# Two dense transformer layers, a second mixer and a 32-expert mixture

A Trainium2 kernel in Tile, and a series of changes to it. Each change is traced through the code, then its result is given.

A `Stream` loads weight units, splits them into high and low parts and hands one to each `get()`; each `get()` advances `st.step` and, before it returns, runs the work that `later` queued on `PRE` and `POST` and that has come due. In `moe`, `hidden` multiplies gathered tokens on TensorE into an `h` bank of PSUM and ScalarE copies that bank to `hs`. `folded` turns two `hs` tiles into `pf`, the activation fills `act[e]`, and `outputs` multiplies `act[e]` into `po`, which ScalarE copies to `osb`. `Group.weights` builds `wdup` products, `turn` transposes them into `self.w`, and `combine` accumulates `osb` through `self.w` into four `y` banks. The loop has `4 * NE + 5` trips, so `outputs` works five trips behind `hidden`; Tile orders engines and slots by the tiles touched.

## The inputs

The reference program's inputs, by name, type and shape:

~~~text
x: float32 [1, 256, 1024]
g_ffn1: float32 [2, 1024]
w_ffn1_gate: float32 [2, 1024, 2816]
w_ffn1_up: float32 [2, 1024, 2816]
w_ffn1_down: float32 [2, 2816, 1024]
g_mix: float32 [2, 1024]
w_in: float32 [2, 1024, 3712]
w_gate: float32 [2, 1024, 3072]
b_gate: float32 [2, 3072]
w_br_a: float32 [2, 1024, 1024]
w_br_b: float32 [2, 128, 1024]
w_br_c: float32 [2, 512, 1024]
w_out: float32 [2, 1024, 1024]
lam_q1: float32 [2, 64]
lam_k1: float32 [2, 64]
lam_q2: float32 [2, 64]
lam_k2: float32 [2, 64]
subln_g: float32 [2, 128]
rel_bias: float32 [32, 10]
g_ffn2: float32 [2, 1024]
w_ffn2_gate: float32 [2, 1024, 2816]
w_ffn2_up: float32 [2, 1024, 2816]
w_ffn2_down: float32 [2, 2816, 1024]
g_final: float32 [1024]
c_2: float32 [1, 1024]
w_ada_2: float32 [1, 1024, 6144]
b_ada_2: float32 [1, 6144]
norm1_w_2: float32 [1, 1024]
w_in_2: float32 [1, 1024, 8208]
gla_gate_w_2: float32 [1, 16, 512]
gla_gate_b_2: float32 [1, 512]
gla_norm_w_2: float32 [1, 256]
w_o_moba_2: float32 [1, 1024, 1024]
w_o_gla_2: float32 [1, 1024, 1024]
b_merge_2: float32 [1, 2048]
w_out_2: float32 [1, 1024, 1024]
norm2_w_2: float32 [1, 1024]
w_router_2: float32 [1, 1024, 32]
b_router_2: float32 [1, 32]
w_exp_in_2: float32 [1, 32, 1024, 2048]
b_exp_in_2: float32 [1, 32, 2048]
w_exp_out_2: float32 [1, 32, 1024, 1024]
b_exp_out_2: float32 [1, 32, 1024]
final_norm_w_2: float32 [1024]
~~~

## The kernel

This version passes the check below. Parts that the changes do not touch are left out, as marked.

~~~python
import math
import numpy as np
import concourse.bacc as bacc
import concourse.bass as bass
import concourse.tile as tile
from concourse import mybir
from concourse.bass_utils import run_bass_kernel_spmd
FT = mybir.dt.float32
FR = mybir.dt.float32r
BF = mybir.dt.bfloat16
I32 = mybir.dt.int32
AF = mybir.ActivationFunctionType
OP = mybir.AluOpType
AX = mybir.AxisListType
PSUM = bass.MemoryType.PSUM
S, D, L = 256, 1024, 2
DFF = 2816
NE, SL = 32, 64
NEG = -1e30
RAW, HL = 3, 5
OUT_ORDER = [*range(4 * NE - 3), 4 * NE - 2, 4 * NE - 3, 4 * NE - 1]
HALVES, WHOLE, DIRECT = range(3)
KIND_IN, KIND_OUT = HALVES, (HALVES, HALVES, HALVES, HALVES)
GLA_LEVELS = [1, 2, 4, 8, 16, 32, 64]
def ks(w, lo, hi, c0, c1):
    return [(w, k, c0, c1) for k in range(lo, hi)]
def first_interleaved(w, blocks):
    return [ks(w, 4 * h, 4 * h + 4, a, b) for h in range(2) for a, b in blocks]
# ... lines 29 to 40 left out
def halves(w, a, b):
    return [ks(w, 0, 4, a, b), ks(w, 4, 8, a, b)]
def groups(w, starts):
    return [[(w, k, c, c + 128) for c in starts[i:i + 2] for k in range(8)] for i in range(0, len(starts), 2)]
# ... lines 45 to 71 left out
def dense_chunks():
    out = []
    for l in range(L):
        out += ffn_chunks(*(("w_ffn1_" + s, l) for s in ("gate", "up", "down")))
        out += mixer_chunks(l)
        out += ffn_chunks(*(("w_ffn2_" + s, l) for s in ("gate", "up", "down")))
    return out + second_chunks()
def width(chunk):
    return sum(c1 - c0 for _, _, c0, c1 in chunk)
# ... lines 81 to 125 left out
def cols(v):
    v = np.asarray(v)
    return np.ascontiguousarray(np.moveaxis(v.reshape(*v.shape[:-1], -1, 128), -1, 0))
# ... lines 129 to 166 left out
def build(tc, I, out):
    nc = tc.nc
    I = {k[2:]: v for k, v in I.items()}
    V, A, T, G, SP = nc.vector, nc.scalar, nc.tensor, nc.gpsimd, nc.sync
    def pool(name, bufs, **kw):
        return tc.tile_pool(name=name, bufs=bufs, reuse_waits="tile", **kw)
    def bcast_row(ap, n, off=0):
        return bass.AP(tensor=ap.tensor, offset=ap.offset + off, ap=[[0, 128], [1, n]])
    def rep(ap, n, axis):
        dims = [list(d) for d in ap.ap]
        dims.insert(axis, [0, n])
        return bass.AP(tensor=ap.tensor, offset=ap.offset, ap=dims)
    opened = {}
    def enter(name, bufs, **kw):
        p = pool(name, bufs, **kw)
        opened[name] = p
        return p.__enter__()
    def leave(*names):
        for n in names:
            opened.pop(n).__exit__(None, None, None)
    con = enter("con", 1)
    head = con.tile([128, 176], FT, name="head")
    SP.dma_start(head, I["head"])
    ident, gains = head[:, :128], head[:, 128:].rearrange("p (a b) -> p a b", a=6)
    x = con.tile([128, 2, D], FT, name="x")
    def load_x(a, b):
        SP.dma_start(x[:, :, a:b], I["x"][:, :, a:b])
    load_x(0, 256)
    ones = con.tile([128, 128], FT, name="ones")
    V.memset(ones, 1.0)
    mhalf = con.tile([128, 8], FT, name="mhalf")
    V.memset(mhalf, -0.5)
    warm = con.tile([128, 8], FT, name="warm")
# ... lines 200 to 204 left out
    class Stream:
# ... lines 206 to 215 left out
        def place(self):
            p, tag = self.raw.pop(0)
            r = p.tile([128, 2048], FT, name="raw", tag=tag)
            self.T[self.d] = (p, tag)
            return r
# ... lines 221 to 233 left out
        def done(self, i):
            del self.R[i]
            p = self.T.pop(i)
            if p not in self.once:
                self.raw.append(p)
                self.load()
        def part(self, name):
            p, tag = self.hl.pop(0)
            self.hl.append((p, tag))
            return p.tile([128, 2048], FR, name=name, tag=tag)
        def convert(self):
# ... lines 245 to 260 left out
            if kind == WHOLE or h:
                self.done(i)
        def more(self, p, tags, once=False):
            for tag in tags:
                if once:
                    self.once.add((p, tag))
                self.raw.insert(0, (p, tag))
                self.load()
        def due(self, q):
            now = [f for n, f in q if n <= self.step]
            q[:] = [(n, f) for n, f in q if n > self.step]
            for f in now:
                f()
        def later(self, q, n, f):
            q.append((self.step + n, f))
        def start(self):
            self.load(2)
            load_x(512, D)
            for _ in range(RAW - 1):
                self.load()
        def fill(self):
            def parts(n):
                return {HALVES: 1, WHOLE: 2, DIRECT: 0}[self.units[n][2]]
            while self.c < len(self.units) and \
                    sum(parts(n) for n in range(self.u, self.c + 1)) <= len(self.hl):
                if self.units[self.c][0] >= self.d:
                    break
                self.convert()
        def get(self):
            if self.u and self.units[self.u - 1][2] == DIRECT:
                self.done(self.units[self.u - 1][0])
            self.step += 1 if self.units[self.u][2] == HALVES else 2
            self.due(self.pre)
            if not self.hold:
                self.fill()
            self.due(self.post)
            if self.u % 2 == 0:
                if self.steps:
                    self.steps.step()
            elif self.side:
                next(self.side, None)
            self.u += 1
            return self.C.pop(self.u - 1)
    def get():
        return st.get()
    def split(hi, lo, src, scale=None):
        if scale is None:
            A.activation(hi, src, AF.Copy)
            V.tensor_tensor(lo, src, hi, OP.subtract)
        else:
            A.activation(hi, src, AF.Copy, scale=scale)
            V.scalar_tensor_tensor(lo, src, scale, hi, op0=OP.mult, op1=OP.subtract)
    def prod(ps, xh, xl, wh, wl, start, stop_):
        T.matmul(ps, lhsT=xh, rhs=wh, start=start, stop=False)
        T.matmul(ps, lhsT=xh, rhs=wl, start=False, stop=False)
        T.matmul(ps, lhsT=xl, rhs=wh, start=False, stop=stop_)
    def mm_tok(ps, X, klist, w, last, mid=None):
        n = len(klist) // 2
        for h in range(2):
# ... lines 320 to 325 left out
            if mid and h == 0:
                mid()
    def wide(p, X, lo=0, hi=8):
        wh, wl = get()
        for i, k in enumerate(range(lo, hi)):
            w = slice(128 * i, 128 * i + 128)
            prod(p, wh[:, w], wl[:, w], X[0][:, k], X[1][:, k], k == 0, k == 7)
    def rms_power(o, ss, scale, eps):
        V.tensor_scalar(o, ss, scale, eps, op0=OP.mult, op1=OP.add)
        n = o.shape[-1]
        G.tensor_tensor(o, o, mhalf[:, :n], op=OP.pow)
# ... lines 337 to 363 left out
    def bank(name="mm"):
        return psA.tile([128, 512], FT, name=name, tag="mm")
    def tbank(name="tp"):
        return psT.tile([128, 512], FT, name=name, tag="tp")
    def two(tile_, k):
        return tile_[:, k:k + 2].rearrange("p a b -> p (a b)")
    def chunk4(h):
        return range(4 * h, 4 * h + 4)
    ada = {"cols": con.tile([128, 2, 8], FT, name="ada_cols")}
    def side_steps():
        oh = ad1.tile([32, 512], FT, name="tb_oh", tag="acc")
        G.dma_start(oh, I["onehot"])
        rb = ad1.tile([32, 10], FT, name="tb_rb")
        G.dma_start(rb, I["rel_bias"])
        dm = ad1.tile([10, 512], FT, name="tb_dm", tag="row")
        G.dma_start(dm, I["dil_mask"])
        c = ad1.tile([128, 8], FT, name="ada_c")
        G.dma_start(c, I["c"])
        bc = ad1.tile([128, 2, 8], FT, name="ada_bc")
# ... lines 383 to 392 left out
        def load(i):
            if i < 96:
                s, k = divmod(i, 8)
                tiles[i] = adp.tile([128, 512], FT, name="ada_w")
                G.dma_start(tiles[i], I["ada"][s // 2, k][:, 512 * (s % 2):512 * (s % 2) + 512])
# ... lines 398 to 401 left out
        for s in range(12):
            acc = ad1.tile([128, 512], FT, name="ada_acc", tag="acc")
# ... lines 404 to 418 left out
            else:
                row = ad1.tile([1, 512], FT, name="ada_row", tag="row")
# ... lines 421 to 426 left out
    def new_xt():
        return (xtp[0].tile([128, 8, S], FR, name="xth"), xtp[0].tile([128, 8, S], FR, name="xtl"))
    def turned(src, k, n=2):
        p = tbank()
        for i in range(n):
            for t in range(2):
                T.transpose(p[:, 256 * i + 128 * t:256 * i + 128 * t + 128],
                            src[:, t, 128 * (k + i):128 * (k + i) + 128], ident)
        return p
# ... lines 436 to 446 left out
    def sumsq(ss, src, half):
        for t in range(2):
            junk = jk.tile([128, 512], BF, name="junk")
            A.activation(junk, src[:, t, 512 * half:512 * half + 512], AF.Square,
                         accum_out=ss[:, 2 * half + t:2 * half + t + 1])
    def rms_of(ss, eps, name="rstd", pre=None):
        r = sm.tile([128, 2], FT, name=name)
        V.tensor_tensor(r, ss[:, 0:2], ss[:, 2:4], OP.add)
        if pre is not None:
            for _ in range(2):
                V.tensor_tensor(r, r, pre, OP.mult)
        rms_power(r, r, 1.0 / D, eps)
        return r
    class Norm:
        def __init__(self, gcol):
            self.g = gcol
            self.X = new_xt()
            self.ss = sm.tile([128, 4], FT, name="ss")
        def half(self, h, squares=True):
            make_xt(self.X, x, h, self.g, None if squares else st.convert)
            self.done = squares
            if squares:
                sumsq(self.ss, x, h)
        def rest(self):
            if not self.done:
                sumsq(self.ss, x, 0)
            self.half(1)
            self.r = rms_of(self.ss, 1e-6)
    def ffn(norm, following):
        X = norm.X
        with pool("ffn", 1) as fp, pool("ffw", 2) as fw:
            hT = (fp.tile([128, 22, S], FR, name="hth"), fp.tile([128, 22, S], FR, name="htl"))
            pend = None
            def turn(j, w, h):
                for c in range(0, w // 128, 2):
                    p = turned(h, c)
                    split(two(hT[0], 4 * j + c), two(hT[1], 4 * j + c), p)
            for j in range(6):
                w = 512 if j < 5 else 256
                pg = [bank("g") for _ in range(2)]
                s = fw.tile([128, 2, 512], FT, name="s")
                def silu():
                    for t in range(2):
                        A.activation(s[:, t, :w], pg[t][:, :w], AF.Silu, scale=norm.r[:, t:t + 1])
                def step(ps, lo, n):
                    mm_tok(ps, X, range(lo, lo + n), w, 7)
                if j == 0:
# ... lines 494 to 514 left out
                h = fw.tile([128, 2, 512], FT, name="h")
# ... lines 516 to 542 left out
        def __init__(self, units):
            self.todo, self.live = list(units), []
        def step(self):
            if self.todo:
                self.live.append(self.todo.pop(0))
            for u in list(self.live):
                if next(u, "end") == "end":
                    self.live.remove(u)
            return bool(self.todo or self.live)
        def finish(self):
            while self.step():
                pass
            st.steps = None
    def mixer(l, norm, next_gain):
        X = norm.X
        lam_init = 0.8 - 0.6 * math.exp(-0.3 * l)
        mp = enter("mx", 1)
        qk = mp.tile([128, 14, S], FT, name="qk")
        bias_t = mp.tile([128, 4096], FT, name="bias", tag="bm")
# ... lines 562 to 564 left out
        yaT = (mp.tile([128, 8, S], FR, name="yah"), mp.tile([128, 8, S], FR, name="yal"))
        rb = mp.tile([128, S], FT, name="rbc")
        lv = mp.tile([128, 4, 64], FT, name="lam_v")
        G.dma_start(lv, bass.AP(tensor=I["lam"].tensor, offset=I["lam"].offset + 256 * l,
                                ap=[[0, 128], [64, 4], [1, 64]]))
        sg = mp.tile([128, 1], FT, name="subln")
# ... lines 571 to 573 left out
        dsr = fo.tile([128, 2, 256], FT, name="dft_s")
        G.dma_start(dsr, I["dft_seq"])
        dcr = fo.tile([128, 256], FT, name="dft_c")
        G.dma_start(dcr, I["dft_ch"])
        ds_ = (fo.tile([128, 2, 256], FR, name="dsh"), fo.tile([128, 2, 256], FR, name="dsl"))
        dc_ = (fo.tile([128, 256], FR, name="dch"), fo.tile([128, 256], FR, name="dcl"))
        ain = (fo.tile([128, 2, D], FR, name="ah"), fo.tile([128, 2, D], FR, name="al"))
        def after_first():
            norm.rest()
            dg = mp.tile([128, 2, 128], FT, name="diag")
            for t in range(2):
                V.tensor_scalar(dg[:, t], ident, norm.r[:, t:t + 1], None, op0=OP.mult)
            return dg
        def row_rstd(dg):
            p = tbank()
            for t in range(2):
                T.matmul(p[:, 128 * t:128 * t + 128], lhsT=ones, rhs=dg[:, t], start=True, stop=True)
            A.activation(rb, p[:, :S], AF.Copy)
# ... lines 592 to 605 left out
        def fourier_a(g2):
# ... lines 607 to 612 left out
            r = (fw.tile([128, 2, 256], FR, name="frh"), fw.tile([128, 2, 256], FR, name="frl"))
            split(two(r[0], 0), two(r[1], 0), p)
            return r
        def fourier_b(g2, r):
# ... lines 617 to 620 left out
            sn = fo.tile([128, 2, 127], FT, name="fsn")
            A.activation(sn, psn[:, :, 1:128], AF.Copy)
            y = fo.tile([128, 2, 256], FT, name="fy")
# ... lines 624 to 647 left out
        vc = vp.tile([128, 2, 512], FT, name="vc")
        vb = vp.tile([128, 2, 384], FT, name="vb")
        ybT = (vp.tile([128, 1, S], FR, name="ybh"), vp.tile([128, 1, S], FR, name="ybl"))
        ycT = (vp.tile([128, 4, S], FR, name="ych"), vp.tile([128, 4, S], FR, name="ycl"))
        ybn = vp.tile([128, 2, 128], FT, name="ybn")
        z = vp.tile([128, 2, 2 * D + 512], FT, name="z")
        lam = vp.tile([128, 4], FT, name="lam")
        lp = a1.tile([128, 2, 64], FT, name="lamp", tag="pT")
# ... lines 656 to 661 left out
        def dil_unit(s, qt):
# ... lines 663 to 665 left out
            lo = aw.tile([128, 3, 256], FT, name="dlog", tag="lo")
# ... lines 667 to 672 left out
            mx = stp.tile([128, 4], FT, name="dmx")
# ... lines 674 to 678 left out
            pT = a1.tile([128, 6, 128], FT, name="dpT", tag="pT")
# ... lines 680 to 693 left out
        def diff_unit(h, qt):
# ... lines 695 to 700 left out
            lo = aw.tile([128, 2, 256], FT, name="flog", tag="lo")
            for m in range(2):
                V.tensor_tensor(lo[:, m], p[m][:, :256], bias[:, 6 + h, c], OP.add)
            f = stp.tile([128, 8], FT, name="fst")
# ... lines 705 to 708 left out
            if h == 0:
                yct[qt] = [vp.tile([128, 4], FT, name=f"frc{qt}"), vp.tile([128, 4], FT, name=f"fss{qt}")]
# ... lines 711 to 718 left out
            aT = a1.tile([128, 2, 128], FT, name="faT", tag="pT")
            A.activation(aT.rearrange("p a b -> p (a b)"), pt[:, :256], AF.Copy)
            yield
            if h == 0:
                yct[qt].append(vp.tile([128, 4, 128], FT, name="fon"))
# ... lines 724 to 729 left out
            junk = jk.tile([128, 512], BF, name="junk")
# ... lines 731 to 741 left out
        def fin_b():
            yield
            yield
            yield
            p = turned(ybn, 0, 1)
            split(ybT[0][:, 0], ybT[1][:, 0], p[:, :S])
# ... lines 748 to 756 left out
        def gate(j, dst):
            bg = zb.tile([128, 512], FT, name="bg")
            G.dma_start(bg, bcast_row(I["b_gate"], 512, 3072 * l + 512 * j))
            ps = [bank("z") for _ in range(2)]
            for h in range(2):
                mm_tok(ps, X, chunk4(h), 512, 7)
            for t in range(2):
                V.scalar_tensor_tensor(dst[:, t], ps[t], norm.r[:, t:t + 1], bg, op0=OP.mult, op1=OP.add)
        def zs(i):
            return z[:, :, 512 * i:512 * i + 512]
# ... lines 767 to 769 left out
        def sigmoid(i):
            A.activation(zs(i), zs(i), AF.Sigmoid)
        sigmoid(2)
        M_t = mp.tile([128, 2, 8, S], FR, name="mrg", tag="bm")
        M = (M_t[:, 0], M_t[:, 1])
        m = mp.tile([128, 2, D], FT, name="m", tag="qk")
        def gated(ps, zz, n, first):
            for t in range(2):
                mm = m[:, t, 512 * n:512 * n + 512]
                if first:
                    V.tensor_tensor(mm, ps[t], zz[:, t], OP.mult)
                else:
                    V.tensor_tensor(zz[:, t], ps[t], zz[:, t], OP.mult)
                    V.tensor_tensor(mm, mm, zz[:, t], OP.add)
# ... lines 784 to 820 left out
    class FinalNorm:
        def __init__(self):
            self.gg = gg = enter("gg", 1, side="right")
            self.gex = gg.tile([128, 12, 128], FR, name="gex")
            self.gmask = gg.tile([128, 7, 128], I32, name="gmask")
            self.gwt = gg.tile([17, 512], FT, name="gwt")
            p = enter("sec", 1, side="right")
            self.gf = p.tile([128, D], FT, name="gf")
            n1 = p.tile([128, 8], FT, name="n1")
            gxr = p.tile([128, 12, 128], FT, name="gxr")
# ... lines 831 to 834 left out
            self.xg = p.tile([128, 2, D], FT, name="xg")
            self.ss = p.tile([128, 4], FT, name="ssx")
            self.sg = p.tile([128, 4], FT, name="ssg")
            self.A1 = p.tile([128, 8], FT, name="A1")
        def half(self, h):
            sl = slice(512 * h, 512 * h + 512)
            for t in range(2):
                V.tensor_tensor(self.xg[:, t, sl], x[:, t, sl], self.gf[:, sl], OP.mult)
            sumsq(self.ss, x, h)
            sumsq(self.sg, self.xg, h)
            if h == 0:
                V.tensor_copy(self.gex, self.gxr)
# ... lines 847 to 857 left out
    def second_mixer(norm):
# ... lines 859 to 861 left out
        MB = enter("moba", 1)
# ... lines 863 to 865 left out
        xs = MB.tile([128, 2, D], FT, name="xs", tag="kT")
        X = new_xt()
        lw = MB.tile([128, 8, S], FT, name="lw", tag="mv")
# ... lines 869 to 882 left out
        qT = MB.tile([128, 8, S], FT, name="mqT")
        rope = MB.tile([128, 2, 2, 16], FT, name="rope")
        G.dma_start(rope, I["rope"])
        causal = MB.tile([128, 128], FT, name="causal")
# ... lines 887 to 889 left out
        def rotate(ps, dst, n):
            nat = nt.tile([128, 2, 512], FT, name="nat")
            for t in range(2):
                A.activation(nat[:, t], ps[t], AF.Copy)
            for t in range(2):
# ... lines 895 to 897 left out
                w = nt.tile([128, 4, 4, 16], FT, name="ropew")
# ... lines 899 to 904 left out
            pend.append((nat, dst, n))
        def turn():
            while pend:
                nat, dst, n = pend.pop(0)
                for c in (0, 2):
                    p = turned(nat, c)
                    A.activation(two(dst, 4 * n + c), p, AF.Copy)
# ... lines 912 to 921 left out
        oa = MB.tile([128, 2, D], FT, name="oa", tag="oa")
        kT = MB.tile([128, 8, S], FT, name="mkT", tag="kT")
        mv = MB.tile([128, 2, D], FT, name="mv", tag="mv")
        mw = enter("mobaw", 3)
        sc = 128 ** -0.5
        def moba_unit(h):
# ... lines 928 to 930 left out
            e = mw.tile([128, 384], FT, name="me")
# ... lines 932 to 934 left out
            f = stp.tile([128, 8], FT, name="mf")
# ... lines 936 to 946 left out
            pT = mw.tile([128, 3, 128], FT, name="mpT")
# ... lines 948 to 972 left out
        QK = p2.tile([128, 4, 2, S], FT, name="gqk", tag="r0")
        gv = p2.tile([128, 2, D], FT, name="gv", tag="r1")
        lg = (gg.tile([128, 2, 512], FR, name="lgh"), gg.tile([128, 2, 512], FR, name="lgl"))
        gl = gg.tile([17, S], FT, name="gl")
# ... lines 977 to 989 left out
        def forget():
            mn = lsw.tile([128, 2, 512], FT, name="lsmin")
            ab = lsw.tile([128, 2, 512], FT, name="lsabs")
# ... lines 993 to 1004 left out
        oaT = (p2.tile([128, 8, S], FR, name="oah", tag="r2"), p2.tile([128, 8, S], FR, name="oal", tag="r3"))
# ... lines 1006 to 1018 left out
        GP = enter("gla", 1)
        gw = enter("glaw", 2)
        ob = GP.tile([128, 2, D], FT, name="ob")
        gr = GP.tile([128, 2, D], FT, name="gr")
        z = GP.tile([128, 2, 2 * D], FT, name="z2")
        obs = GP.tile([128, 8], FT, name="obs")
        nw = GP.tile([128, 256], FT, name="gnw")
        G.dma_start(nw, bcast_row(I["gla_norm"], 256))
        cross = {}
        def gla_unit(h, t):
            tok = slice(128 * t, 128 * t + 128)
            E = gw.tile([128, 8, 128], FT, name="gE")
# ... lines 1031 to 1044 left out
            if t == 0:
                cross[h] = GP.tile([128, 128], FT, name="gcr")
                V.tensor_copy(cross[h], E[:, 7])
            yield
            Sc = gw.tile([128, 2, 128], FT, name="gS")
# ... lines 1050 to 1069 left out
            junk = jk.tile([128, 512], BF, name="junk")
# ... lines 1071 to 1073 left out
        for j in range(6):
# ... lines 1075 to 1080 left out
            else:
                bg = zb.tile([128, 512], FT, name="bg")
# ... lines 1083 to 1098 left out
        obT = (p2.tile([128, 8, S], FR, name="obh", tag="r0"), p2.tile([128, 8, S], FR, name="obl", tag="r1"))
        M = new_xt()
# ... lines 1101 to 1150 left out
    class Router:
        def __init__(self):
# ... lines 1153 to 1156 left out
            def load(p, name, src, shape):
                t = p.tile(shape, FT, name=name)
                G.dma_start(t, src)
                return t
# ... lines 1161 to 1166 left out
            self.b2 = rt.tile([128, 8], FT, name="b2")
# ... lines 1168 to 1174 left out
            self.h2 = (ep.tile([128, 2, D], FR, name="h2h"), ep.tile([128, 2, D], FR, name="h2l"))
            self.wgt = ep.tile([128, 2, NE], FT, name="wgt")
            self.pos = ep.tile([128, 2, NE], FT, name="pos")
            self.wT = ep.tile([NE, 2, 128], FT, name="wgtT")
            self.most = ep.tile([1, 2], I32, name="most")
            self.lgt = bp.tile([128, 2, NE], FT, name="lgt")
            self.sel = bp.tile([128, 2, NE], FT, name="sel")
            self.m8 = bp.tile([128, 2, 8], FT, name="m8")
            self.nm = bp.tile([128, 2], FT, name="nm")
            self.den = bp.tile([128, 4], FT, name="den")
            self.oh = bp.tile([128, 2, 256], FR, name="oh0")
            self.ss = sm.tile([128, 4], FT, name="ss")
        def prepare(self):
            A2, self.wb = self.A2, self.n2[:, :8 * NE].rearrange("p (a b) -> p a b", a=8)
            V.scalar_tensor_tensor(A2, A2, 1.0, self.n2, op0=OP.add, op1=OP.mult)
            V.tensor_tensor(self.wb, self.wr, rep(self.b2, NE, 2), OP.mult)
            self.gA = self.n2
        def bias(self):
            p = tbank()
            for k in range(8):
                T.matmul(p[:, :NE], lhsT=ones, rhs=self.wb[:, k], start=k == 0, stop=k == 7)
            V.tensor_tensor(self.br, p[:, :NE], self.br, OP.add)
        def place(self, xa, hT, hn):
            self.xa, self.hn = xa, hn
            self.hT = hT.rearrange("p a (b c) -> p (a b) c", c=S)
            V.tensor_tensor(self.gA, self.g1, self.A2, OP.mult)
            for t in range(2):
                V.tensor_tensor(xa[:, t], x[:, t], self.A2, OP.mult)
        def squares(self, n):
            sumsq(self.ss, x, n)
            if n:
                self.r = rms_of(self.ss, 1e-5)
        def turn(self, n):
            if n:
                self.p = [bank("logits") for _ in range(2)]
                self.partial(0)
            for t in range(2):
                p = tbank()
                for i in range(4):
                    T.transpose(p[:, 128 * i:128 * i + 128],
                                self.xa[:, t, 512 * n + 128 * i:512 * n + 128 * i + 128], ident)
                A.activation(self.hT[:, 4 * n:4 * n + 4, 128 * t:128 * t + 128],
                             p.rearrange("p (a b) -> p a b", a=4), AF.Copy)
            if n:
                self.partial(1)
        def partial(self, n):
            for t in range(2):
                for k in range(4 * n, 4 * n + 4):
                    T.matmul(self.p[t][:, :NE], lhsT=self.hT[:, k, 128 * t:128 * t + 128], rhs=self.wr[:, k],
                             start=k == 0, stop=k == 7)
        def choose(self):
            lgt, sel, m8, pos, den, h2, hn = self.lgt, self.sel, self.m8, self.pos, self.den, self.h2, self.hn
            def normed(n):
                sl = slice(512 * n, 512 * n + 512)
                A.activation(hn[:, 1, sl], self.xa[:, 1, sl], AF.Copy, scale=self.r[:, 1:2])
                G.tensor_tensor(hn[:, 1, sl], hn[:, 1, sl], self.B2[:, sl], OP.add)
                V.scalar_tensor_tensor(hn[:, 0, sl], self.xa[:, 0, sl], self.r[:, 0:1], self.B2[:, sl],
                                       op0=OP.mult, op1=OP.add)
                for t in range(2):
                    A.activation(h2[0][:, t, sl], hn[:, t, sl], AF.Copy)
            def rest(n):
                sl = slice(512 * n, 512 * n + 512)
                for t in range(2):
                    V.tensor_tensor(h2[1][:, t, sl], hn[:, t, sl], h2[0][:, t, sl], OP.subtract)
            for t in range(2):
                V.scalar_tensor_tensor(lgt[:, t], self.p[t][:, :NE], self.r[:, t:t + 1], self.br,
                                       op0=OP.mult, op1=OP.add)
            normed(0)
            for t in range(2):
                V.max(m8[:, t], lgt[:, t])
            V.tensor_scalar(self.nm, m8[:, :, 0], -1.0, None, op0=OP.mult)
            V.memset(m8[:, :, 4:8], 3.0e38)
# ... lines 1247 to 1249 left out
            p = tbank()
            T.matmul(p[:, 0:2 * NE], lhsT=self.before, rhs=sel.rearrange("p a b -> p (a b)"), start=True, stop=False)
            T.matmul(p[:, NE:2 * NE], lhsT=ones, rhs=sel[:, 0], start=False, stop=True)
            rest(0)
            normed(1)
            V.scalar_tensor_tensor(pos, p[:, :2 * NE].rearrange("p (a b) -> p a b", a=2), 1.0, sel,
                                   op0=OP.add, op1=OP.mult)
            V.tensor_scalar(pos, pos, -1.0, None, op0=OP.add)
            self.places(0, self.oh)
            rest(1)
            p = tbank()
            for t in range(2):
                T.matmul(p[:, 0:NE], lhsT=ones, rhs=sel[:, t], start=t == 0, stop=t == 1)
            V.tensor_reduce(den[0:1, 0:1], p[0:1, 0:NE], axis=AX.X, op=OP.max)
            V.tensor_copy(self.most[:, 0:1], den[0:1, 0:1])
            st.fill()
        def places(self, g, oh):
            for t in range(2):
                V.tensor_tensor(oh[:, t].rearrange("p (a b) -> p a b", a=4),
                                rep(self.pos[:, t, 4 * g:4 * g + 4], SL, 2), rep(self.slots, 4, 1), OP.is_equal)
        def weigh(self):
            wgt, den = self.wgt, self.den
            for t in range(2):
                A.activation(wgt[:, t], self.lgt[:, t], AF.Exp, bias=self.nm[:, t:t + 1])
            V.tensor_tensor(wgt, wgt, self.sel, OP.mult)
            V.tensor_reduce(den[:, 0:2], wgt, axis=AX.X, op=OP.add)
            V.reciprocal(den[:, 2:4], den[:, 0:2])
            V.tensor_tensor(wgt, wgt, rep(den[:, 2:4], NE, 2), OP.mult)
            G.dma_start(poswgt[0], self.pos)
            G.dma_start(poswgt[1], wgt)
    def moe(router):
        pos, wgt, h2, slots, fold, ebias = (getattr(router, n) for n in ("pos", "wgt", "h2", "slots", "fold", "ebias"))
        w2 = enter("ew2", 2)
        w1 = enter("ew1", 1)
        actp = enter("act", 3)
        leave("rt", "psT", "psA")
        ypp = enter("psY", 1, space=PSUM)
        php = enter("psH", 2, space=PSUM)
        pop = enter("psO", 1, space=PSUM)
        pfp = enter("psF", 1, space=PSUM)
        def hbank(name):
            return php.tile([128, 512], FT, name=name, tag="h")
        y = [[ypp.tile([128, 512], FT, name=f"y{t}{n}") for n in range(2)] for t in range(2)]
        xgp = enter("xg", 1)
        PRE, POST, later = st.pre, st.post, st.later
        class Group:
            def __init__(self, g):
                self.g = g
                self.oh = w2.tile([128, 2, 256], FR, name="oh") if g else router.oh
                p, tags = ((xgp, ("xga", "xgb")), (xtp[0], ("xth", "xtl")))[g % 2]
                self.x = [p.tile([128, 4, 4, 2, SL], FR, name="xgt", tag=tag) for tag in tags]
                self.w = w2.tile([128, 4, 2, 128], FT, name="ohw")
                self.todo = [lambda k=k: later(PRE, 1, self.gather(k)) for k in range(8 if g else 0)] + \
                            [lambda e=e: self.weights(e) for e in (0, 2)]
                if g:
                    router.places(g, self.oh)
            def gather(self, k, p=None):
                p = hbank("gat") if p is None else p
                for i in range(2):
                    for t in range(2):
                        T.matmul(p[:, 256 * i:256 * i + 256], lhsT=h2[i][:, t, 128 * k:128 * k + 128],
                                 rhs=self.oh[:, t], start=t == 0, stop=t == 1)
                return lambda: A.activation(self.x[k // 4][:, k % 4].rearrange("p e c s -> p c e s"),
                                            p.rearrange("p (c e s) -> p c e s", c=2, e=4), AF.Copy)
            def pair(self, k):
                for f in [self.gather(i, y[i % 4 // 2][i % 2]) for i in (k, k + 1)]:
                    f()
            def weights(self, e):
                ds_ = []
                for t in range(2):
                    d = w2.tile([128, 2, 2, SL], FT, name="wdup")
                    oh = self.oh[:, t].bitcast(FT)
                    for i in range(2):
                        n = 4 * self.g + e + i
                        A.activation(d[:, i], rep(oh[:, SL * (e + i):SL * (e + i + 1)], 2, 1), AF.Copy,
                                     scale=wgt[:, t, n:n + 1])
                    ds_.append(d)
                def turn():
                    p = hbank("wts")
                    for t in range(2):
                        for i in range(2):
                            T.transpose(p[:, 256 * i + 128 * t:256 * i + 128 * t + 128],
                                        ds_[t][:, i].rearrange("p a b -> p (a b)"), ident)
                    later(PRE, 1, lambda: A.activation(self.w[:, e:e + 2].rearrange("p a b c -> p (a b c)"), p,
                                                       AF.Copy))
                later(POST, 4, turn)
            def step(self):
                if self.todo:
                    self.todo.pop(0)()
        def flush():
            while PRE or POST:
                st.step += 1
                st.due(PRE)
                st.due(POST)
        grp = {0: Group(0)}
        for k in (0, 2):
            grp[0].pair(k)
        act, osb = {}, {}
        def combine(e, n, t):
            T.matmul(y[t][n], lhsT=grp[e // 4].w[:, e % 4, t], rhs=osb[e, n], start=e == 0, stop=e == NE - 1)
        unit = {}
        def weigh(ps, x, k, start, stop_):
            n = k % 4
            if n == 0 or n == 2 and unit["kind"] == HALVES:
                unit["kind"] = st.units[st.u][2]
                unit["w"] = get()
            wh, wl = unit["w"]
            if unit["kind"] == HALVES:
                n %= 2
            sl = slice(512 * n, 512 * n + 512)
            x = x.rearrange("p c s -> p (c s)")
            if unit["kind"] == DIRECT:
                T.matmul(ps, lhsT=x.bitcast(FT), rhs=wh[:, sl], start=start, stop=stop_)
            else:
                T.matmul(ps, lhsT=x, rhs=wh[:, sl], start=start, stop=False)
                T.matmul(ps, lhsT=x, rhs=wl[:, sl], start=False, stop=stop_)
        def hidden(e, j):
            X = grp[e // 4].x
            ph = hbank("hid")
            for k in range(8):
                if e + j == 0 and k in (2, 4):
                    grp[0].pair(k + 2)
                weigh(ph, X[k // 4][:, k % 4, e % 4], k, k == 0, k == 7)
            hs = w2.tile([128, 512], FT, name="hs")
            later(PRE, 1, lambda: A.activation(hs, ph, AF.Copy))
            hss[j % 2] = hs
            if j % 2:
                later(POST, 3 if e < NE - 1 or j < 3 else 2, lambda e=e, j=j, h=dict(hss): folded(e, j // 2, h))
        hss, vs = {}, {}
        def folded(e, hf, hss):
            pf = pfp.tile([128, 2, 4, SL], FT, name="pf")
            for j in range(2):
                for c in range(4):
                    T.matmul(pf[:, c // 2, 2 * j + c % 2], lhsT=hss[j][:, 128 * c:128 * c + 128], rhs=fold,
                             start=True, stop=True)
            if hf == 0:
                vs[0] = w1.tile([128, 2, 8, SL], FT, name="v")
            v = vs[0]
            b = ebias[:, e, 8 * hf:8 * hf + 8].rearrange("p (a b) -> p a b", a=2)
            V.tensor_tensor(v[:, :, 4 * hf:4 * hf + 4], pf, rep(b, SL, 3), OP.add)
            if e == NE - 1:
                activate(e, 4 * hf, 4 * hf + 4, 3 - hf)
            elif hf:
                activate(e, 0, 8, 3 if e else 2)
        def activate(e, lo_, hi_, d):
            glu, lin = vs[0][:, 0, lo_:hi_], vs[0][:, 1, lo_:hi_]
            V.tensor_scalar(glu, glu, 7.0, None, op0=OP.min)
            V.tensor_scalar(lin, lin, 7.0, -7.0, op0=OP.min, op1=OP.max)
            V.scalar_tensor_tensor(lin, lin, 1.0, glu, op0=OP.add, op1=OP.mult)
            sg = w1.tile([128, hi_ - lo_, SL], FT, name="sg", tag="sg")
            hi, lo = (act[e][:, lo_:hi_, i] for i in range(2))
            later(PRE, d, lambda: A.activation(sg, glu, AF.Sigmoid, scale=1.702))
            later(POST, d, lambda: V.tensor_tensor(lin, lin, sg, OP.mult))
            later(PRE, 2 * d, lambda: A.activation(hi, lin, AF.Copy))
            later(POST, 2 * d, lambda: V.tensor_tensor(lo, lin, hi, OP.subtract))
        pos_ = {}
        def outputs(e, j):
            n, kh = divmod(j, 2)
            if kh == 0:
                pos_[n] = pop.tile([128, 512], FT, name="po") if e < NE - 1 or n == 0 else hbank("po")
            po = pos_[n]
            for k in range(4 * kh, 4 * kh + 4):
                weigh(po, act[e][:, k], k, k == 0, k == 7)
            if kh:
                osb[e, n] = w2.tile([128, 512], FT, name="osb")
                if e < NE - 1:
                    later(PRE, 1, lambda: A.activation(osb[e, n], po, AF.Copy))
                    if n:
                        later(POST, 3, lambda: [combine(e, m, t) for m in range(2) for t in range(2)])
                else:
                    A.activation(osb[e, n], po, AF.Copy)
        def bias_part():
            p = hbank("wT")
            for t in range(2):
                T.transpose(p[:NE, 128 * t:128 * t + 128], wgt[:, t], ident)
            later(PRE, 1, lambda: A.activation(router.wT.rearrange("p a b -> p (a b)"), p[:NE, :256], AF.Copy))
        def bias_sum(t):
            for n in range(2):
                T.matmul(y[t][n], lhsT=router.wT[:, t], rhs=router.bo[:, 512 * n:512 * n + 512], start=False, stop=False)
        fin = []
        ss = sm.tile([128, 4], FT, name="ss")
        def gated_sum(t):
            for n in range(2):
                sl = slice(512 * n, 512 * n + 512)
                tmp = w2.tile([128, 512], FT, name="osb")
                V.tensor_tensor(tmp, y[t][n], fin[0][:, sl], OP.mult)
                V.tensor_tensor(x[:, t, sl], x[:, t, sl], tmp, OP.add)
                squares(n, t)
        def squares(n, t):
            junk = jk.tile([128, 512], BF, name="junk")
            A.activation(junk, x[:, t, 512 * n:512 * n + 512], AF.Square, accum_out=ss[:, 2 * n + t:2 * n + t + 1])
        for q in range(4 * NE + 5):
            e, j = divmod(q, 4)
            if q == 1:
                router.weigh()
            if q == 17:
                later(POST, 1, bias_part)
            if q in (20, 22):
                later(POST, 1, lambda: bias_sum(q // 2 - 10))
            if q == 12:
                count = nc.values_load(router.most[:, 0:1], min_val=0, max_val=S,
                                       skip_runtime_bounds_check_because="a count of at most S tokens")
            if q == 26:
                leave("bp")
                fp = enter("fin", 1, side="right")
                for src in (bcast_row(mods, D, 3 * D), bcast_row(I["final_norm"], D)):
                    fin.append(fp.tile([128, D], FT, name=f"fin{len(fin)}"))
                    G.dma_start(fin[-1], src)
            if e < NE:
                if j == 0:
                    act[e] = actp.tile([128, 8, 2, SL], FR, name="act")
# ... lines 1461 to 1463 left out
            if q in (2, 3):
                grp[0].step()
            g = e // 4 + 1
            if e % 4 >= 1 and g < NE // 4:
                grp[g].step()
            elif e % 4 == 0 and j == 3 and g < NE // 4:
                grp[g] = Group(g)
        flush()
        for t in range(2):
            for n in range(2):
                combine(NE - 1, n, t)
        for t in range(2):
            gated_sum(t)
        leave("xg", "act", "ew1", "ew2", "xt", "p2")
        leave("psF", "psO", "psH", "psY")
        yp = enter("yout", 1)
        ys = yp.tile([128, 2, D], FT, name="ys")
# ... lines 1481 to 1483 left out
        def final():
            for t in range(2):
                r = sm.tile([128, 1], FT, name="rfin")
                V.tensor_tensor(r, ss[:, t:t + 1], ss[:, 2 + t:3 + t], OP.add)
                rms_power(r, r, 1.0 / D, 1e-5)
                if t:
                    V.tensor_tensor(ys[:, t], x[:, t], fin[1], OP.mult)
                    A.activation(ys[:, t], ys[:, t], AF.Copy, scale=r)
                else:
                    V.scalar_tensor_tensor(ys[:, t], x[:, t], r, fin[1], op0=OP.mult, op1=OP.mult)
        final()
        with tc.If(count > SL):
# ... lines 1496 to 1499 left out
            final()
        leave("psR", "rest1", "rest")
        SP.dma_start(out[:, 0], ys[:, 0])
        A.dma_start(out[:, 1], ys[:, 1])
    def rest(e, fp, f1, pp, h2, slots, g2):
        one = bass.ds(e, 1)
        def bk(name):
            return pp.tile([128, 512], FT, name=name, tag="r")
        def weights(src):
            w = fp.tile([128, 2048], FT, name="rw")
            SP.dma_start(w, src.rearrange("a p n -> (a p) n"))
            return w
        pw = f1.tile([128, 2, 2], FT, name="rpw")
# ... lines 1513 to 1515 left out
        eb = f1.tile([128, 16], FT, name="reb")
        SP.dma_start(eb, I["exp_bias"][:, one].rearrange("p a n -> p (a n)"))
        for b in range(1, S // SL):
            ohf = f1.tile([128, 2, SL], FT, name="rohf")
            oh = f1.tile([128, 2, SL], FR, name="roh")
            pt = bk("rt")
            for t in range(2):
                V.tensor_scalar(ohf[:, t], slots, float(SL * b), pw[:, 0, t:t + 1], op0=OP.add, op1=OP.is_equal)
                V.tensor_copy(oh[:, t], ohf[:, t])
                V.tensor_scalar(ohf[:, t], ohf[:, t], pw[:, 1, t:t + 1], None, op0=OP.mult)
                T.transpose(pt[:SL, 128 * t:128 * t + 128], ohf[:, t], ident)
            wt = f1.tile([SL, 2, 128], FT, name="rwt")
            V.tensor_copy(wt.rearrange("p a b -> p (a b)"), pt[:SL, :256])
            xg = f1.tile([128, 8, SL], FT, name="rxg")
            for k in range(8):
                p = bk("rx")
                for i in range(2):
                    for t in range(2):
                        T.matmul(p[:, :SL], lhsT=h2[i][:, t, 128 * k:128 * k + 128], rhs=oh[:, t],
                                 start=i + t == 0, stop=i + t == 2)
                V.tensor_copy(xg[:, k], p[:, :SL])
            ac = f1.tile([128, 8, SL], FT, name="rac")
            hs = f1.tile([SL, 2, 512], FT, name="rhs")
            for j in range(4):
                p = bk("rh")
                for h in range(2):
                    w = weights(I["exp_in"][one, j, h])
                    for i in range(4):
                        k = 4 * h + i
                        T.matmul(p[:SL, :], lhsT=xg[:, k], rhs=w[:, 512 * i:512 * i + 512], start=k == 0, stop=k == 7)
                V.tensor_copy(hs[:, j % 2], p[:SL, :])
                if j % 2 == 0:
                    continue
                hf = j // 2
                pf = bk("rf")
                for jj in range(2):
                    for c in range(4):
                        o = 4 * (c // 2) + 2 * jj + c % 2
                        T.transpose(pf[:, SL * o:SL * o + SL], hs[:, jj, 128 * c:128 * c + 128], ident[:SL, :SL])
                v = f1.tile([128, 8, SL], FT, name="rv")
                V.tensor_tensor(v, pf.rearrange("p (a b) -> p a b", a=8), rep(eb[:, 8 * hf:8 * hf + 8], SL, 2), OP.add)
                V.tensor_scalar(v, v, 7.0, None, op0=OP.min)
                sg = f1.tile([128, 4, SL], FT, name="rsg")
# ... lines 1559 to 1562 left out
            for n in range(2):
# ... lines 1564 to 1569 left out
                os_ = f1.tile([SL, 512], FT, name="ros")
                V.tensor_copy(os_, p[:SL, :])
                sl = slice(512 * n, 512 * n + 512)
                for t in range(2):
                    p = bk("rc")
                    T.matmul(p, lhsT=wt[:, t], rhs=os_, start=True, stop=True)
                    d = f1.tile([128, 512], FT, name="rd")
# ... lines 1577 to 1598 left out
def kernel(**inputs):
    arrays = layout({k: np.asarray(v) for k, v in inputs.items()})
    nc = bacc.Bacc("TRN2", target_bir_lowering=False, num_devices=1)
    I = {k: nc.dram_tensor(k, v.shape, mybir.dt.from_np(v.dtype), kind="ExternalInput").ap() for k, v in arrays.items()}
    out = nc.dram_tensor("out", (128, 2, D), FT, kind="ExternalOutput").ap()
# ... lines 1604 to 1608 left out
~~~

## The check

Each version is built for the chip and then run in the instruction-level simulator with its race detector on. The run must end, and the outputs must be finite and agree with the reference within bounds. A version can fail by a data race (a PSUM bank conflict among them), a semaphore race, a deadlock, NaN or inf, wrong values, a read of memory that it has not written, or a refusal by the build. The simulator fills memory that was never written with NaN and refuses most reads of bytes that still belong to an earlier tile. Tile gives a tile its slot at its first write; tiles of one tag take their slots in the order in which the code first writes them, while other ready work may be reordered; a deadlock over slots is found when the kernel is built.

## Change 1, to the kernel above

~~~diff
--- before.py
+++ after.py
@@ -1280,7 +1280,6 @@
     def moe(router):
         pos, wgt, h2, slots, fold, ebias = (getattr(router, n) for n in ("pos", "wgt", "h2", "slots", "fold", "ebias"))
         w2 = enter("ew2", 2)
-        w1 = enter("ew1", 1)
         actp = enter("act", 3)
         leave("rt", "psT", "psA")
         ypp = enter("psY", 1, space=PSUM)
@@ -1318,11 +1317,10 @@
                 ds_ = []
                 for t in range(2):
                     d = w2.tile([128, 2, 2, SL], FT, name="wdup")
-                    oh = self.oh[:, t].bitcast(FT)
-                    for i in range(2):
-                        n = 4 * self.g + e + i
-                        A.activation(d[:, i], rep(oh[:, SL * (e + i):SL * (e + i + 1)], 2, 1), AF.Copy,
-                                     scale=wgt[:, t, n:n + 1])
+                    oh = self.oh[:, t].rearrange("p (a b) -> p a b", a=4)[:, e:e + 2]
+                    wg = rep(wgt[:, t, 4 * self.g + e:4 * self.g + e + 2], SL, 2)
+                    for c in range(2):
+                        G.tensor_tensor(d[:, :, c], oh, wg, OP.mult)
                     ds_.append(d)
                 def turn():
                     p = hbank("wts")
@@ -1332,7 +1330,7 @@
                                         ds_[t][:, i].rearrange("p a b -> p (a b)"), ident)
                     later(PRE, 1, lambda: A.activation(self.w[:, e:e + 2].rearrange("p a b c -> p (a b c)"), p,
                                                        AF.Copy))
-                later(POST, 4, turn)
+                later(POST, 6, turn)
             def step(self):
                 if self.todo:
                     self.todo.pop(0)()
@@ -1372,36 +1370,30 @@
                 weigh(ph, X[k // 4][:, k % 4, e % 4], k, k == 0, k == 7)
             hs = w2.tile([128, 512], FT, name="hs")
             later(PRE, 1, lambda: A.activation(hs, ph, AF.Copy))
-            hss[j % 2] = hs
-            if j % 2:
-                later(POST, 3 if e < NE - 1 or j < 3 else 2, lambda e=e, j=j, h=dict(hss): folded(e, j // 2, h))
-        hss, vs = {}, {}
-        def folded(e, hf, hss):
-            pf = pfp.tile([128, 2, 4, SL], FT, name="pf")
-            for j in range(2):
-                for c in range(4):
-                    T.matmul(pf[:, c // 2, 2 * j + c % 2], lhsT=hss[j][:, 128 * c:128 * c + 128], rhs=fold,
-                             start=True, stop=True)
-            if hf == 0:
-                vs[0] = w1.tile([128, 2, 8, SL], FT, name="v")
-            v = vs[0]
-            b = ebias[:, e, 8 * hf:8 * hf + 8].rearrange("p (a b) -> p a b", a=2)
-            V.tensor_tensor(v[:, :, 4 * hf:4 * hf + 4], pf, rep(b, SL, 3), OP.add)
-            if e == NE - 1:
-                activate(e, 4 * hf, 4 * hf + 4, 3 - hf)
-            elif hf:
-                activate(e, 0, 8, 3 if e else 2)
-        def activate(e, lo_, hi_, d):
-            glu, lin = vs[0][:, 0, lo_:hi_], vs[0][:, 1, lo_:hi_]
-            V.tensor_scalar(glu, glu, 7.0, None, op0=OP.min)
-            V.tensor_scalar(lin, lin, 7.0, -7.0, op0=OP.min, op1=OP.max)
-            V.scalar_tensor_tensor(lin, lin, 1.0, glu, op0=OP.add, op1=OP.mult)
-            sg = w1.tile([128, hi_ - lo_, SL], FT, name="sg", tag="sg")
-            hi, lo = (act[e][:, lo_:hi_, i] for i in range(2))
-            later(PRE, d, lambda: A.activation(sg, glu, AF.Sigmoid, scale=1.702))
-            later(POST, d, lambda: V.tensor_tensor(lin, lin, sg, OP.mult))
-            later(PRE, 2 * d, lambda: A.activation(hi, lin, AF.Copy))
-            later(POST, 2 * d, lambda: V.tensor_tensor(lo, lin, hi, OP.subtract))
+            later(POST, 3 if e < NE - 1 or j < 3 else 2, lambda: folded(e, j, hs))
+        pfs = {}
+        def folded(e, j, hs):
+            if j % 2 == 0:
+                pfs[0] = pfp.tile([128, 8, SL], FT, name="pf")
+            pf = pfs[0]
+            for c in range(4):
+                T.matmul(pf[:, 4 * (c // 2) + 2 * (j % 2) + c % 2], lhsT=hs[:, 128 * c:128 * c + 128], rhs=fold,
+                         start=True, stop=True)
+            if j % 2 == 0:
+                return
+            hf = j // 2
+            v = w2.tile([128, 8, SL], FT, name="v")
+            V.tensor_tensor(v, pf, rep(ebias[:, e, 8 * hf:8 * hf + 8], SL, 2), OP.add)
+            V.tensor_scalar(v[:, 0:4], v[:, 0:4], 7.0, None, op0=OP.min)
+            V.tensor_scalar(v[:, 4:8], v[:, 4:8], 7.0, -7.0, op0=OP.min, op1=OP.max)
+            V.scalar_tensor_tensor(v[:, 4:8], v[:, 4:8], 1.0, v[:, 0:4], op0=OP.add, op1=OP.mult)
+            sg = w2.tile([128, 4, SL], FT, name="sg")
+            hi, lo = (act[e][:, 4 * hf:4 * hf + 4, i] for i in range(2))
+            d = 3 if e < NE - 1 or j < 3 else 2
+            later(PRE, d, lambda: A.activation(sg, v[:, 0:4], AF.Sigmoid, scale=1.702))
+            later(POST, d, lambda: V.tensor_tensor(v[:, 4:8], v[:, 4:8], sg, OP.mult))
+            later(PRE, 2 * d, lambda: A.activation(hi, v[:, 4:8], AF.Copy))
+            later(POST, 2 * d, lambda: V.tensor_tensor(lo, v[:, 4:8], hi, OP.subtract))
         pos_ = {}
         def outputs(e, j):
             n, kh = divmod(j, 2)
@@ -1414,8 +1406,7 @@
                 osb[e, n] = w2.tile([128, 512], FT, name="osb")
                 if e < NE - 1:
                     later(PRE, 1, lambda: A.activation(osb[e, n], po, AF.Copy))
-                    if n:
-                        later(POST, 3, lambda: [combine(e, m, t) for m in range(2) for t in range(2)])
+                    later(POST, 3, lambda: [combine(e, n, t) for t in range(2)])
                 else:
                     A.activation(osb[e, n], po, AF.Copy)
         def bias_part():
@@ -1474,7 +1465,7 @@
                 combine(NE - 1, n, t)
         for t in range(2):
             gated_sum(t)
-        leave("xg", "act", "ew1", "ew2", "xt", "p2")
+        leave("xg", "act", "ew2", "xt", "p2")
         leave("psF", "psO", "psH", "psY")
         yp = enter("yout", 1)
         ys = yp.tile([128, 2, D], FT, name="ys")
~~~

The change drops `w1`, moves the `wdup` product from ScalarE to GpSimd, runs `turn` six steps after `weights` instead of four, folds each `hs` separately into `pf`, activates each half and combines each `n` alone. Two things are to be checked: whether every `wdup` slot can be freed by its `turn` without waiting on the writes queued behind it, and whether `act[e]` is fully written before `outputs` reads it.

Count steps from the loop's start: a `HALVES` unit adds one per `get()`, so `hidden` takes four and `outputs` two. `weights(0)` is written after trip 2 at step 12, `weights(2)` after trip 3 at step 16, and the first `turn` at step 18. The tiles of `weights(0)` fill both `wdup` slots, so the products of `weights(2)` wait on GpSimd. `turn` needs an `h` bank: trip 4's `hid` holds one, trip 3's `hid` the other, and `A.activation(hs, ph, AF.Copy)` empties the latter at step 17. ScalarE carries no `wdup` write ahead of that copy. The bank comes free, the transposes run, and both slots are released.

For expert 0, the fold of blocks 0 to 3 ends at step 11 and they are written at 17; that of blocks 4 to 7 ends at 19 and they are written at 25. `outputs(0, 0)` reads the first four from step 25, `outputs(0, 1)` the others from 31. With `hidden(NE - 1, 3)` ending at step E, the last expert's halves are written at E - 3 and E + 6; `OUT_ORDER` reads them first at E + 5 and E + 9. Each half precedes its reader.

Verdict: it passes the check.

Result: the version passed the check.

## Change 2, to the kernel above

~~~diff
--- before.py
+++ after.py
@@ -1332,7 +1332,7 @@
                                         ds_[t][:, i].rearrange("p a b -> p (a b)"), ident)
                     later(PRE, 1, lambda: A.activation(self.w[:, e:e + 2].rearrange("p a b c -> p (a b c)"), p,
                                                        AF.Copy))
-                later(POST, 4, turn)
+                later(POST, 6, turn)
             def step(self):
                 if self.todo:
                     self.todo.pop(0)()
@@ -1374,7 +1374,7 @@
             later(PRE, 1, lambda: A.activation(hs, ph, AF.Copy))
             hss[j % 2] = hs
             if j % 2:
-                later(POST, 3 if e < NE - 1 or j < 3 else 2, lambda e=e, j=j, h=dict(hss): folded(e, j // 2, h))
+                later(POST, 3 if e < NE - 1 or j < 3 else 2, lambda: folded(e, j // 2, dict(hss)))
         hss, vs = {}, {}
         def folded(e, hf, hss):
             pf = pfp.tile([128, 2, 4, SL], FT, name="pf")
@@ -1385,19 +1385,18 @@
             if hf == 0:
                 vs[0] = w1.tile([128, 2, 8, SL], FT, name="v")
             v = vs[0]
-            b = ebias[:, e, 8 * hf:8 * hf + 8].rearrange("p (a b) -> p a b", a=2)
-            V.tensor_tensor(v[:, :, 4 * hf:4 * hf + 4], pf, rep(b, SL, 3), OP.add)
-            if e == NE - 1:
-                activate(e, 4 * hf, 4 * hf + 4, 3 - hf)
-            elif hf:
-                activate(e, 0, 8, 3 if e else 2)
-        def activate(e, lo_, hi_, d):
-            glu, lin = vs[0][:, 0, lo_:hi_], vs[0][:, 1, lo_:hi_]
+            for i in range(2):
+                b = 8 * hf + 4 * i
+                V.tensor_tensor(v[:, i, 4 * hf:4 * hf + 4], pf[:, i], rep(ebias[:, e, b:b + 4], SL, 2), OP.add)
+            if hf == 0:
+                return
+            glu, lin = v[:, 0], v[:, 1]
             V.tensor_scalar(glu, glu, 7.0, None, op0=OP.min)
             V.tensor_scalar(lin, lin, 7.0, -7.0, op0=OP.min, op1=OP.max)
             V.scalar_tensor_tensor(lin, lin, 1.0, glu, op0=OP.add, op1=OP.mult)
-            sg = w1.tile([128, hi_ - lo_, SL], FT, name="sg", tag="sg")
-            hi, lo = (act[e][:, lo_:hi_, i] for i in range(2))
+            sg = w1.tile([128, 8, SL], FT, name="sg")
+            hi, lo = (act[e][:, :, i] for i in range(2))
+            d = 3 if e < NE - 1 else 2
             later(PRE, d, lambda: A.activation(sg, glu, AF.Sigmoid, scale=1.702))
             later(POST, d, lambda: V.tensor_tensor(lin, lin, sg, OP.mult))
             later(PRE, 2 * d, lambda: A.activation(hi, lin, AF.Copy))
~~~

The change delays `turn` to six steps, copies `hss` only when the fold runs, splits the bias add, and activates each expert once, after its second fold. Two things are to be checked: whether `act[e]` for the first and last experts is written before `outputs` reads it, and whether `wdup` slots can be freed by `turn` without depending on work behind the next `weights` call's writes.

`act[e]` is now written once, 2·`d` steps after the second fold. For expert 0, `hidden(0, 3)` ends at step 16, the fold runs at 19 and both copies at 25, where `outputs(0, 0)` opens; `get()` runs `pre` and `post` before returning, so the writes come first. For the last expert, let `hidden(NE - 1, 3)` end at step E: fold at E + 2, copies at E + 6. Two `outputs` calls for expert 30 take four steps, so `outputs(NE - 1, 0)` reads blocks 0 and 1 at E + 5. That is a fault, but one of execution.

The build meets another first. `weights(0)` at step 12 fills both `wdup` slots until `turn` at step 18. `weights(2)` at step 16 puts copies on ScalarE that wait for those slots. `turn` waits for an `h` bank; the two are held by the `hid` tiles of trips 3 and 4. Trip 3's bank is freed by the `hs` copy of step 17, which stands on ScalarE behind the waiting copies, and the kernel's `tc.manual_schedule()` keeps each engine's instructions in the order written. The slots deadlock when the kernel is built.

Verdict: it deadlocks.

Result: the version deadlocked.

~~~text
DeadlockException: Deadlock detected!
Tile wts_13098 (needed by I-13099, InstMatmult from kernel.py::1331) is waiting for a slot of tag 'h' of pool 'psH' (bufs=2); all of that tag's slots are held by hid_13040, hid_13084.
Tile wdup_13071 (needed by I-13072, InstActivation from kernel.py::1324) is waiting for a slot of tag 'wdup' (without tag= or offset=, a tile's tag is its name) of pool 'ew2' (bufs=2); all of that tag's slots are held by wdup_13034, wdup_13037.
Tile raw_13096 (needed by I-13097, InstDMACopy from kernel.py::227) is waiting for a slot of tag 'r2' of pool 'p2' (bufs=1); all of that tag's slots are held by raw_12830.
If the tiles on a line above must be live at the same time, raise bufs= for their tag or give some of them another tag.
  line 1603, in kernel: with tile.TileContext(nc) as tc:
~~~

## Change 3, on top of change 1

~~~diff
--- before.py
+++ after.py
@@ -1317,10 +1317,11 @@
                 ds_ = []
                 for t in range(2):
                     d = w2.tile([128, 2, 2, SL], FT, name="wdup")
-                    oh = self.oh[:, t].rearrange("p (a b) -> p a b", a=4)[:, e:e + 2]
-                    wg = rep(wgt[:, t, 4 * self.g + e:4 * self.g + e + 2], SL, 2)
-                    for c in range(2):
-                        G.tensor_tensor(d[:, :, c], oh, wg, OP.mult)
+                    oh = self.oh[:, t].bitcast(FT)
+                    for i in range(2):
+                        n = 4 * self.g + e + i
+                        A.activation(d[:, i], rep(oh[:, SL * (e + i):SL * (e + i + 1)], 2, 1), AF.Copy,
+                                     scale=wgt[:, t, n:n + 1])
                     ds_.append(d)
                 def turn():
                     p = hbank("wts")
~~~

The change returns the `wdup` product from GpSimd to scaled ScalarE copies, while `turn` stays six steps after the `weights` call. Two things are to be checked: whether the two `wdup` slots can be freed by `turn` without depending on ScalarE work behind the next `weights` call's writes, and whether each copy pairs its `oh` slice with the `wgt` column of the same expert.

`w2 = enter("ew2", 2)` gives tag `wdup` two slots, and one `weights` call takes both. From the loop's start each of the first five trips is four steps of `hidden`, so `weights(0)` is written at step 12, `weights(2)` at step 16, and `later(POST, 6, turn)` puts the first transposes at step 18. The copies of `weights(2)` now stand on ScalarE and wait for slots that only those transposes release.

The transposes write `wts`, an `h` tile. Both banks of `psH` are taken, by the `hid` of trip 3 and the `hid` of trip 4. Trip 3's bank is released by `A.activation(hs, ph, AF.Copy)`, written at step 17, behind the copies of step 16 on the same engine. The kernel is traced inside `tc.manual_schedule()`, which makes ScalarE keep its instructions in the order written, so that copy cannot pass them. Slot, transpose, bank and copy wait on one another.

The pairing is right: `places` puts expert `4 * g + a` in block `a` of `oh`, and the copy joins block `e + i` with column `4 * self.g + e + i`. It cannot break the circle.

Verdict: it deadlocks.

Result: the version deadlocked.

~~~text
DeadlockException: Deadlock detected!
Tile wts_13107 (needed by I-13108, InstMatmult from kernel.py::1330) is waiting for a slot of tag 'h' of pool 'psH' (bufs=2); all of that tag's slots are held by hid_13040, hid_13091.
Tile wdup_13078 (needed by I-13079, InstActivation from kernel.py::1323) is waiting for a slot of tag 'wdup' (without tag= or offset=, a tile's tag is its name) of pool 'ew2' (bufs=2); all of that tag's slots are held by wdup_13034, wdup_13037.
Tile raw_13105 (needed by I-13106, InstDMACopy from kernel.py::227) is waiting for a slot of tag 'r2' of pool 'p2' (bufs=1); all of that tag's slots are held by raw_12830.
If the tiles on a line above must be live at the same time, raise bufs= for their tag or give some of them another tag.
  line 1596, in kernel: with tile.TileContext(nc) as tc:
~~~

## Change 4, to the kernel above

~~~diff
--- before.py
+++ after.py
@@ -1374,7 +1374,7 @@
             later(PRE, 1, lambda: A.activation(hs, ph, AF.Copy))
             hss[j % 2] = hs
             if j % 2:
-                later(POST, 3 if e < NE - 1 or j < 3 else 2, lambda e=e, j=j, h=dict(hss): folded(e, j // 2, h))
+                later(POST, 3 if e < NE - 1 or j < 3 else 2, lambda: folded(e, j // 2, dict(hss)))
         hss, vs = {}, {}
         def folded(e, hf, hss):
             pf = pfp.tile([128, 2, 4, SL], FT, name="pf")
~~~

The change makes the deferred lambda in `hidden` take `e` and `j` from the enclosing call and copy `hss` when it runs rather than when it is queued. Two things are to be checked: whether `folded` runs before a later `hidden` replaces an entry of `hss`, and whether both `hs` tiles still hold their slots in `w2` when its matmuls read them.

`hss[j % 2] = hs` stands after the eight `weigh` calls of `hidden`, which take four steps. Let `hidden(e, 1)` end at step T. `folded` is queued for T + 3, and `dict(hss)` is taken then. The next `hidden` ends at T + 4 in the first trips and at T + 6 once `outputs` adds two steps, so its assignment comes after. The same count holds for `j` of 3, and after `hidden(NE - 1, 3)` no `hidden` follows. `e` and `j` are parameters of `hidden`, so every lambda sees the values of its own call, and `folded` receives the two tiles of its own pair.

Tag `hs` has two slots in `w2`. The pair is written one step after each of its `hidden` calls, the second at T + 1. The third `hs` is first written one step after the next `hidden`, at T + 5 or later, while the eight fold matmuls are written at T + 3. That write waits until they have read the older tile. The matmuls need the one `pf` bank, whose previous reader, a VectorE add, was written at least eight steps before. Both tiles are live when read.

Verdict: it passes the check.

Result: the version passed the check.
